# A change to a kernel

A Trainium2 kernel in raw Bass. Each change is traced through the code before it is run; then its result is given, and at the end why.

## The inputs

From the reference program:

~~~python
D_MODEL = 1024
BATCH = 1
SEQ = 128
DEPTH = 1
DEC_BATCH = 1
DEC_SEQ = 1024
PAST_LEN = 128
GRID_W = 64
H_A = 8
N_A = 64
D_A = H_A * N_A
H_B = 8
N_B = 64
D_B = H_B * N_B
LORA_W = 64
LORA_A = 64
LORA_G = 128
D_A_COLS = 3 * D_A + LORA_W + LORA_A + LORA_G
D_IN = D_A_COLS + 3 * D_B
WIN_R = 8
WIN_C = 16
N_EXPERTS = 16
EC_FACTOR = 2
D_EXPERT = 2816
RMS_EPS = 1e-6
GN_EPS = 64e-5
ATTN_SCALE = N_B ** -0.5
NEG_INF = -1e30
kernel_name = 'hybrid_rwkv7_natten_ec_diffusion_step'
_drawn_inputs = setup_inputs
def setup_inputs(seed: int = 0) -> dict:
    key = jax.random.key(seed)
    ks = jax.random.split(key, 40)
    nrm = lambda i, shape, s: jax.random.normal(ks[i], shape, jnp.float32) * s
    return {
        'x_prompt': nrm(0, (BATCH, SEQ, D_MODEL), 1.0),
        'x_sample': nrm(1, (DEC_BATCH, DEC_SEQ, D_MODEL), 1.0),
        'cache_na_k': nrm(2, (DEC_BATCH, DEPTH, PAST_LEN, H_B, N_B), 1.0),
        'cache_na_v': nrm(3, (DEC_BATCH, DEPTH, PAST_LEN, H_B, N_B), 1.0),
        'state_rwkv': nrm(4, (DEC_BATCH, DEPTH, 2, H_A, N_A, N_A), 0.5),
        'c': nrm(5, (DEC_BATCH, D_MODEL), 1.0),
        'c_ctx': nrm(6, (D_MODEL,), 1.0),
        'final_norm_g': 1.0 + nrm(7, (D_MODEL,), 0.05),
        'norm1_g': 1.0 + nrm(8, (DEPTH, D_MODEL), 0.05),
        'norm2_g': 1.0 + nrm(9, (DEPTH, D_MODEL), 0.05),
        'w_mod': nrm(10, (DEPTH, D_MODEL, 6 * D_MODEL), D_MODEL ** -0.5),
        'b_mod': nrm(11, (DEPTH, 6 * D_MODEL), 0.01),
        'w_in': nrm(12, (DEPTH, D_MODEL, D_IN), D_MODEL ** -0.5),
        'mu_prev': jax.random.uniform(ks[13], (DEPTH, D_A_COLS), jnp.float32, 0.0, 0.5),
        'mu_next': jax.random.uniform(ks[14], (DEPTH, D_A_COLS), jnp.float32, 0.0, 0.5),
        'w0': nrm(15, (DEPTH, 2, D_A), 0.5),
        'w_up': nrm(16, (DEPTH, 2, LORA_W, D_A), LORA_W ** -0.5),
        'a0': nrm(17, (DEPTH, 2, D_A), 0.5),
        'a_up': nrm(18, (DEPTH, 2, LORA_A, D_A), LORA_A ** -0.5),
        'g_up': nrm(19, (DEPTH, LORA_G, D_A), LORA_G ** -0.5),
        'k_k': 0.85 + nrm(20, (DEPTH, D_A), 0.05),
        'k_a': 1.0 + nrm(21, (DEPTH, D_A), 0.05),
        'r_k': nrm(22, (DEPTH, H_A, N_A), 0.1),
        'gn_g': 1.0 + nrm(23, (DEPTH, D_A), 0.05),
        'gn_b': nrm(24, (DEPTH, D_A), 0.01),
        'rpb': nrm(25, (DEPTH, H_B, 2 * WIN_R - 1, 2 * WIN_C - 1), 0.1),
        'w_out': nrm(26, (DEPTH, D_MODEL, D_MODEL), D_MODEL ** -0.5),
        'router': nrm(27, (DEPTH, D_MODEL, N_EXPERTS), D_MODEL ** -0.5),
        'e_gate': nrm(28, (DEPTH, N_EXPERTS, D_MODEL, D_EXPERT), D_MODEL ** -0.5),
        'e_up': nrm(29, (DEPTH, N_EXPERTS, D_MODEL, D_EXPERT), D_MODEL ** -0.5),
        'e_down': nrm(30, (DEPTH, N_EXPERTS, D_EXPERT, D_MODEL), D_EXPERT ** -0.5),
    }
def setup_inputs(seed=0):
    import zlib
    import numpy as np
    out = dict(_drawn_inputs(seed))
    spreads = {}
    factors = {'state_rwkv': 6.437, 'b_mod': 2.846, 'gn_g': 2.879, 'gn_b': 23.551, 'rpb': 3.77}
    for name, (base, spread) in spreads.items():
        noise = np.random.default_rng([zlib.crc32(name.encode()), seed]).standard_normal(out[name].shape)
        drawn = base * np.exp(spread * noise) if base else spread * noise
        out[name] = __import__('jax').numpy.asarray(drawn.astype(out[name].dtype))
    for name, factor in factors.items():
        out[name] = (out[name] * factor).astype(out[name].dtype)
    return out
~~~

## The kernel

This version passes the check below. Parts that the changes do not touch are left out, as marked.

~~~python
from contextlib import ExitStack
import concourse.bass as bass
from concourse import mybir
F32 = mybir.dt.float32
BF16 = mybir.dt.bfloat16
I32 = mybir.dt.int32
U32 = mybir.dt.uint32
ALU = mybir.AluOpType
ACT = mybir.ActivationFunctionType
AX = mybir.AxisListType
P = 128
D = 1024
# ... lines 13 to 15 left out
NT = NS + NP
TILES = NT // P
CH = 64
CHUNKS = NT // CH
HEADS = 8
HN = 64
# ... lines 22 to 25 left out
GRID = 64
WR, WC = 8, 16
NE = 16
# ... lines 29 to 37 left out
NEG = -1e30
DECAY = 0.6065306597126334
# ... lines 40 to 46 left out
    at = 32 * (i * P // HALF_TOKENS)
# ... lines 48 to 52 left out
class Chip:
# ... lines 54 to 60 stand in the diff
        self.sems.append(self.nc.alloc_semaphore(name))
        return self.sems[-1]
# ... lines 63 to 70 left out
class Link:
    def __init__(self, eng, sem, chip=None):
        self.eng, self.sem, self.base, self.count, self.chip = eng, sem, 0, 0, chip
    def __call__(self, ins):
        self.count += 1
        ins.then_inc(self.sem, 1)
        if self.chip:
            self.chip.hold(self.eng, self.sem, self.base + self.count)
        else:
            self.eng.wait_ge(self.sem, self.base + self.count)
    def enter(self, i, per):
        self.start, self.per = self.base + self.count, per
        self.base, self.count = i * per + self.start, 0
    def leave(self, times):
        assert self.count == self.per, (self.sem, self.count)
        self.base, self.count = self.start + times * self.per, 0
def rows_view(ap, n, row=0):
    return bass.AP(tensor=ap.tensor, offset=row * P, ap=[[P, n], [1, P]])
def head(K, A):
# ... lines 90 to 93 left out
    TW = 32
    CT = GC // 512
    ctx = ExitStack()
    with ctx:
        def sb(name, shape, dt=F32):
            return K.sb("h_" + name, shape, dt, ctx=ctx)
        def sem(name):
            return K.sem("h_" + name)
# ... lines 102 to 116 left out
        bank = K.bank
# ... lines 118 to 365 left out
def rwkv(K, A):
    nc = K.nc
    ctx = ExitStack()
    LV = 5
    GR = TILES
    STEPS = 2 * GR
# ... lines 372 to 374 left out
    with ctx:
        def sb(name, shape, dt=F32):
            return K.sb("r_" + name, shape, dt, ctx=ctx)
# ... lines 378 to 387 left out
        r, k, v, kk, kds, t0, t1, sig, aa = (sb(n, [P, NT]) for n in
                                             ("r", "k", "v", "kk", "kds", "t0", "t1", "sig", "aa"))
        QR = [sb(f"QR{d}", [P, 2, NT]) for d in range(2)]
        Q, R = [QR[d][:, 0, :] for d in range(2)], [QR[d][:, 1, :] for d in range(2)]
        B, KB = ([sb(f"{n}{d}", [P, NT]) for d in range(2)] for n in "BK")
        mid = sb("mid", [P, 2, 2, CHUNKS])
        e1 = sb("e1", [P, 2, CHUNKS])
        e12 = sb("e12", [P, 2, CHUNKS])
        M = [sb(f"M{i}", [P, 2, 2, 2, 2 * CH]) for i in range(3)]
        TW = [sb(f"TW{i}", [P, 2, 2, 2, CH]) for i in range(2)]
# ... lines 398 to 408 stand in the diff
        w_in = [sem(f"w_in{i}") for i in range(2)]
# ... lines 410 to 430 left out
        mm, m_ok, n0_ok, w0_ok = sem("M_psum"), sem("M_ok"), sem("N0_ok"), sem("W0_ok")
        vps, v_ok = sem("vtok_psum"), sem("vtok_ok")
        tps, tok_ok = sem("tok_psum"), sem("tok_ok")
        kvps, kv_ok = sem("PVKV_psum"), sem("PVKV_ok")
        t0ps, t0_ok, tw_ok = sem("T0_psum"), sem("T0_ok"), sem("TW_ok")
        xps, x_ok, yps = sem("X_psum"), sem("X_ok"), sem("TW_psum")
# ... lines 437 to 442 stand in the diff
            if j > LAST:
                return j if d == 0 else CHUNKS - 1 - (j - LAST - 1)
            return j if d == 0 else LAST - j
        def piece(d, j):
            return slice(chunk_of(d, j) * CH, (chunk_of(d, j) + 1) * CH)
        with nc.Block() as block:
            @block.sync
            def _(sp):
                def gate_weights(p):
                    for d in range(2):
                        sp.dma_start(wup[d][0:HN, :], A["w_up"][0, d, :, p * P:(p + 1) * P]).then_inc(up_in, 16)
                        sp.dma_start(wup[d][HN:P, :], A["a_up"][0, d, :, p * P:(p + 1) * P]).then_inc(up_in, 16)
                    sp.dma_start(gup[:, :], A["g_up"][0, :, p * P:(p + 1) * P]).then_inc(up_in, 16)
                def gate_weights(p):
                    for d in range(2):
                        sp.dma_start(wup[d][0:HN, :], A["w_up"][0, d, :, p * P:(p + 1) * P]).then_inc(up_in, 16)
# ... lines 459 to 498 left out
            def _(pe):
# ... lines 500 to 527 left out
                    return last
# ... lines 529 to 540 stand in the diff
                    full(K.head_ones[:, :], aa, 3).then_inc(bonus_ps, 1)
# ... lines 542 to 544 left out
                def finish_var(p):
                    pe.wait_ge(sqd, p + 1)
                    head_sums(t1, 0).then_inc(var_ps, 1)
# ... lines 548 to 550 left out
                for p in range(PAIRS):
# ... lines 552 to 585 left out
                    gates(1, slice(HN, P)).then_inc(ag_ps, 1)
# ... lines 587 to 594 left out
                    for d in range(2):
                        for hs in HS:
                            last = nc.tensor.matmul(bank[6][hs, d * HN:(d + 1) * HN], ST[hs, d, :], K.idc[hs, :],
# ... lines 598 to 600 left out
                    pe.wait_ge(prep_ok, p + 1)
# ... lines 602 to 648 stand in the diff
                        for d in range(2):
# ... lines 650 to 658 stand in the diff
                            if lev == 1:
                                pe.wait_ge(t0_ok, p * (2 * GR) + 2 * g + d + 1)
# ... lines 661 to 725 stand in the diff
                            for hs in HS:
                                last = nc.tensor.matmul(bank[7][hs, d * CH:(d + 1) * CH], U[hs, d, :],
# ... lines 728 to 738 stand in the diff
                            inverse_start(g)
                            level_X(g, 1)
                        if g:
                            state_Z(j)
# ... lines 743 to 759 stand in the diff
                            level_X(g, 2)
                        if g:
                            state_S(j)
                        if g < GR:
                            level_Y(g, 2)
# ... lines 765 to 790 left out
            def _(act):
# ... lines 792 to 807 left out
                def finish(p):
# ... lines 809 to 811 left out
                    nc.scalar.activation(rs[0:96, :], bank[0][0:96, 0:THIRD], ACT.Sqrt, bias=K.eps[0:96, 2:3],
                                         scale=1.0 / HN).then_inc(root_ok, 1)
                for p in range(PAIRS):
# ... lines 815 to 826 left out
                    def decays(d):
# ... lines 828 to 832 left out
                        nc.scalar.activation(e12[:, d, :], mid[:, d, 1, :], ACT.Exp,
                                             scale=-DECAY).then_inc(exps_ok, 1)
# ... lines 835 to 868 left out
                    nc.scalar.activation(aa[:, :], aa[:, :], ACT.Identity, scale=pv[:, 11:12],
                                         bias=pc[:, 3:4]).then_inc(aff_ok, 1)
                    act.wait_ge(gate_ps, p + 1)
                    full(gate, 3, ACT.Copy).then_inc(gate_ok, 1)
# ... lines 873 to 908 stand in the diff
# ... lines 909 to 926 left out
            def _(pool):
                pool.memset(prow[:, :], 0.0).then_inc(prow_ok, 1)
                for p in range(PAIRS):
                    for d in range(2):
                        pool.wait_ge(exps_ok, p * 2 + (d + 1))
                        pool.wait_ge(shifted, p * 3 + 3)
                        pool.wait_ge(kk_ok, p + 1)
                        nc.gpsimd.tensor_tensor(Q[d][:, :], Q[d][:, :], kk[:, :], ALU.mult)
                        nc.gpsimd.tensor_tensor(R[d][:, :], R[d][:, :], r[:, :], ALU.mult).then_inc(rq_ok, 1)
                    pool.wait_ge(aff_ok, p * 2 + 2)
                    nc.gpsimd.tensor_tensor(kds[:, :], kds[:, :], aa[:, :], ALU.add).then_inc(kds_ok, 1)
            @block.vector
            def _(dve):
# ... lines 940 to 1030 left out
                for p in range(PAIRS):
                    pv, pc = pv2[p % 2], pc2[p % 2]
                    def block(i, out):
# ... lines 1034 to 1074 left out
                    last.then_inc(s_ok, 1)
                    def masked(g, d):
                        dve.wait_ge(mm, p * (2 * GR) + 2 * g + d + 1)
                        V.tensor_tensor(M[g % 3][:, d, :, :, :].rearrange("p i q t -> p (i q) t"),
                                        bank[d][:, :].rearrange("p (n t) -> p n t", t=P),
                                        K.causal[:, d, :, :].rearrange("p q t -> p (q t)").unsqueeze(1)
                                        .broadcast_to([P, 4, P]), ALU.mult).then_inc(m_ok, 1)
                    def inverse_start(g):
                        dve.wait_ge(m_ok, p * (2 * GR) + 2 * g + 2)
                        for d in range(2):
                            last = V.tensor_tensor(N0[:, d, :, :], M[g % 3][:, d, :, 0, 0:CH],
                                                   K.level[:, 1 - d, 0, :].unsqueeze(1).broadcast_to([P, 2, CH]),
                                                   ALU.mult)
# ... lines 1088 to 1099 stand in the diff
                        for d in range(2):
                            dve.wait_ge(yps, p * (2 * GR * LV) + g * (2 * LV) + 2 * (lev - 1) + d + 1)
                            if lev == 1:
                                dve.wait_ge(t0_ok, p * (2 * GR) + 2 * g + d + 1)
# ... lines 1104 to 1118 stand in the diff
                        if j == LAST:
                            return
                        dve.wait_ge(s_ok, p * (STEPS + 1) + j + 1)
                        for d in range(2):
                            c = chunk_of(d, j)
                            last = V.scalar_tensor_tensor(SK[:, d, :], S[:, d, :], e12[:, d, c:c + 1],
                                                          KV[g % 2][:, d, i, :], ALU.mult, ALU.add)
                        last.then_inc(sk_ok, 1)
                    def state_S(j):
                        if j == LAST:
                            dve.wait_ge(ops, p * STEPS + j + 1)
                            dve.wait_ge(s_ok, p * (STEPS + 1) + j + 1)
                            V.memset(S[:, :, :], 0.0).then_inc(s_ok, 1)
                            return
                        n = j + 1 if j < LAST else j
                        dve.wait_ge(sps, p * (STEPS - 1) + n)
# ... lines 1135 to 1141 stand in the diff
                    for d in range(2):
# ... lines 1143 to 1186 left out
def attention(K, A):
    nc = K.nc
    ctx = ExitStack()
    ROWS = NS // GRID
    SLOTS = 2 * WR
# ... lines 1192 to 1199 left out
    NU = len(units)
    ALL = PAIRS * NU
    TURNS = (0, 1, 2, 5)
    HS = [slice(h * HN, (h + 1) * HN) for h in range(2)]
    with ctx:
        def sb(name, shape, dt=F32):
            return K.sb("t_" + name, shape, dt, ctx=ctx)
        def sem(name):
            return K.sem("t_" + name)
# ... lines 1209 to 1211 left out
        vtok = [sb(f"vtok{i}", [P, TILES, P]) for i in range(2)]
# ... lines 1213 to 1222 left out
        bank = K.bank
# ... lines 1224 to 1227 left out
        q_ok, k_ok, v_ok = sem("q_ok"), sem("k_ok"), sem("v_ok")
        kv_st = sem("kv_stored")
        g_chain = sem("pool_chain")
        s_ps, s_ok, m_ok, e_ok = sem("score_psum"), sem("score_ok"), sem("max_ok"), sem("exp_ok")
        r_ok, n_ok, pt_ps, pta_ok, ptv_ok = (sem(n) for n in ("recip_ok", "probs_ok", "PT_psum", "PT_act", "PT_dve"))
        o_ps, o_ok, wo_in = sem("O_psum"), sem("O_ok"), sem("wo_in")
# ... lines 1234 to 1327 left out
                def piece(p, n, chunks):
                    b, c = divmod(n, 3)
                    at, m = PIECES[c]
                    if chunks[0] == 0:
                        if c == 0 and (p or b == 2):
                            pe.wait_ge(w_in[b], 16 * (p + (1 if b == 2 else 0)))
                        if p == 0 and n >= 6:
                            pe.wait_ge(v_ok, n - 5)
                        elif p and n == 0:
                            pe.wait_ge(q_ok, 3 * p)
                            pe.wait_ge(t_ok, 4 * p)
                        elif p and n - 1 in TURNS:
                            pe.wait_ge(t_ok, count(p, 4, TURNS.index(n - 1) + 1))
                        elif p:
                            pe.wait_ge((v_ok, k_ok, q_ok)[(n - 1) // 3], count(p, 3, (n - 1) % 3 + 1))
                    for kc in chunks:
                        last = nc.tensor.matmul(piece_bank(p, n)[:, 0:m], wblk[b][:, kc, :], K.hT[:, kc, at:at + m],
                                                start=(kc == 0), stop=(kc == KD - 1))
                    if chunks[-1] == KD - 1:
                        last.then_inc(proj, 1)
# ... lines 1348 to 1622 left out
def mod_row(K, part, s, n=P):
    return bass.AP(tensor=K.dram["mod_rows"].tensor, offset=(2 * KD * part + s) * P, ap=[[0, n], [2 * P, KD], [1, P]])
def output(K, A):
    nc = K.nc
    ctx = ExitStack()
    with ctx:
        def sb(name, shape, dt=F32):
            return K.sb("o_" + name, shape, dt, ctx=ctx)
        def sem(name):
            return K.sem("o_" + name)
# ... lines 1633 to 1643 left out
        bank = K.bank
        row_in, x_in = sem("rows_in"), [sem(f"x_in{i}") for i in range(2)]
        v_chain, x2_ok, sq_ok, ms_ok, rt_ok, h2_ok = (sem(n) for n in ("dve_chain", "x2", "sumsq", "meansq", "root", "h2"))
# ... lines 1647 to 1653 stand in the diff
            def store(sp, i):
# ... lines 1655 to 1661 left out
            def _(sp):
                sp.dma_start(router[:, :, :], A["router"].rearrange("l (k p) e -> p (l k) e", p=P))\
                  .then_inc(router_in, 16)
                for i in (2, 3):
                    sp.dma_start(xt[i % 2][:, :], A["x_sample"][0, i * P:(i + 1) * P, :]).then_inc(x_in[i % 2], 16)
                sp.dma_start(s2[:, 0, :], K.first_s2).then_inc(row_in, 16)
                sp.dma_start(sh2[:, 0, :], K.first_sh2).then_inc(row_in, 16)
                sp.dma_start(s2[:, 1, :], mod_row(K, SC2, 1)).then_inc(row_in, 16)
                sp.dma_start(sh2[:, 1, :], mod_row(K, SH2, 1)).then_inc(row_in, 16)
                for i in range(TILES):
                    if 2 <= i < TILES - 2:
                        sp.wait_ge(x2_ok, i + 1)
                        src = A["x_sample"][0, (i + 2) * P:(i + 3) * P, :] if i + 2 < 8 else A["x_prompt"][0, :, :]
                        sp.dma_start(xt[i % 2][:, :], src).then_inc(x_in[i % 2], 16)
                    store(sp, i)
                for i in range(2):
                    sp.wait_ge(h2_st[i], 16 * len(range(i, TILES, 2)))
                sp.wait_ge(z_st, 16 * TILES)
# ... lines 1680 to 1689 stand in the diff
                    if i - 2 >= AHEAD:
# ... lines 1691 to 1735 left out
            def _(act):
# ... lines 1737 to 1773 left out
            def _(dve):
# ... lines 1775 to 1801 left out
                def normed(i):
# ... lines 1803 to 1810 left out
                    scale, shift = (K.first_s2, K.first_sh2) if i < 3 else (s2[:, s, :], sh2[:, s, :])
# ... lines 1812 to 1830 left out
def topk(K, A):
    nc = K.nc
    ctx = ExitStack()
    A_, B_, Q_ = slice(0, NE), slice(32, 32 + NE), slice(64, 64 + NE)
    with ctx:
# ... lines 1836 to 1848 stand in the diff
                sp.dma_start(K.dram["idxq"][:, :], idx[Q_, 0:CAPP]).then_inc(listed, 16)
                sp.dma_start(K.dram["gateq"][:, :], val[Q_, 0:CAPP]).then_inc(listed, 16)
                sp.wait_ge(listed, 32)
                for dst, name in ((K.idxq, "idxq"), (K.gateq, "gateq")):
                    sp.dma_start(dst[:, :], bass.AP(tensor=K.dram[name].tensor, offset=0, ap=[[1, P], [P, 2]]),
                                 allow_slow_non_contiguous=True).then_inc(loaded, 16)
                sp.wait_ge(loaded, 32)
            @block.vector
            def _(dve):
# ... lines 1858 to 1870 left out
                V.tensor_copy(lists[:, :, :], K.bank[0][:, 0:2 * P].rearrange("p (j n) -> p j n", j=2)[:, :, 0:LANES])\
                 .then_inc(lists_ok, 1)
                dve.wait_ge(lists_ok, 1)
                V.tensor_copy(K.idxp[:, :], lists[0:CAPP, 0, Q_])
                V.tensor_copy(K.gatep[:, :], lists[0:CAPP, 1, Q_])
                dve.wait_ge(swapped, 1)
# ... lines 1877 to 1881 left out
                link(V.tensor_tensor(first[:, :], apart[:, :], other[:, 0, :], ALU.add))
                link(V.tensor_copy(K.idx[:, :], first[:, :]))
            @block.tensor
            def _(pe):
                pe.wait_ge(picked, 1)
                for j, src in enumerate((idxf, val)):
# ... lines 1888 to 1894 stand in the diff
    ctx = ExitStack()
# ... lines 1896 to 1900 left out
    with ctx:
        def sb(name, shape, dt=F32):
            return K.sb("e_" + name, shape, dt, ctx=ctx)
        def sem(name):
            return K.sem("e_" + name)
# ... lines 1906 to 1919 left out
        bank = K.bank
# ... lines 1921 to 1925 left out
        d_ps, ya_ok, yv_ok, y_ps, s_ok = (sem(n) for n in ("down_psum", "yT_act", "yT_dve", "y_psum", "y_scaled"))
# ... lines 1927 to 2323 left out
def trunk(nc, A):
    ctx = ExitStack()
    with ctx:
        K = Chip(nc, ctx)
# ... lines 2328 to 2331 left out
        K.ident = K.sb("ident", [P, P])
        K.eps = K.sb("eps", [P, 3])
        K.vecT = K.sb("vecT", [P, V_ROWS])
# ... lines 2335 to 2341 stand in the diff
        K.gatep = K.sb("gatep", [CAPP, NE])
        K.idxq = K.sb("idxq", [P, 2], U32)
        K.gateq = K.sb("gateq", [P, 2])
# ... lines 2345 to 2354 left out
                K.idc = K.sb("idc", [P, CH], ctx=scan)
# ... lines 2356 to 2383 left out
def kernel(**inputs):
# ... lines 2385 to 2389 left out
    for name in _INS:
        a = np.ascontiguousarray(inputs[name])
        arrays["in_" + name] = a
        A[name] = nc.dram_tensor("in_" + name, a.shape, mybir.dt.from_np(a.dtype), kind="ExternalInput").ap()
    for name, shape in _OUTS:
        A[name] = nc.dram_tensor("out_" + name, shape, F32, kind="ExternalOutput").ap()
# ... lines 2396 to 2398 left out
~~~

## The check

Each version is built for the chip and then run in the instruction-level simulator with its race detector on. The run must end, and the outputs must be finite and agree with the reference within bounds. A version can fail by a data race, a semaphore race, a deadlock, NaN or inf, wrong values, a read of memory that it has not written, or a refusal by the build. The simulator fills memory that was never written with NaN and refuses most reads of bytes that still belong to an earlier tile.

## Change 1, to the kernel above

~~~diff
--- before.py
+++ after.py
@@ -54,7 +54,8 @@
     def __init__(self, nc, ctx):
         self.nc, self.ctx, self.dram, self.sems = nc, ctx, {}, []
         self.passed = nc.alloc_semaphore("passed")
-        self.bank = [ctx.enter_context(nc.psum_tensor(f"bank{i}", [P, 512], F32)) for i in range(8)]
+        self.psum = ctx.enter_context(nc.psum_tensor("banks", [P, 8, 512], F32))
+        self.bank = [self.psum[:, i, :] for i in range(8)]
     def sb(self, name, shape, dt=F32, ctx=None):
         return (ctx or self.ctx).enter_context(self.nc.sbuf_tensor(name, shape, dt))
     def sem(self, name):
@@ -398,11 +399,15 @@
         X = sb("X", [P, 2, 2, CH])
         N0 = sb("N0", [P, 2, 2, CH])
         tok = [sb(f"tok{i}", [P, 2, 2, 2, CH]) for i in range(2)]
-        vtok = sb("vtok", [P, CHUNKS, HN])
+        vtok = [sb(f"vtok{d}", [P, CHUNKS, HN]) for d in range(2)]
+        W0 = sb("W0", [P, 2, CH])
         PV = [sb(f"PV{i}", [P, 2, 2, HN]) for i in range(2)]
         KV = [sb(f"KV{i}", [P, 2, 2, HN]) for i in range(2)]
         Z, U, S, SK, ST = (sb(n, [P, 2, HN]) for n in ("Z", "U", "S", "SK", "ST"))
         HS = [slice(h * HN, (h + 1) * HN) for h in range(2)]
+        VBANKS = ((16, 18, (4, 6), 0), (0, 8, (2, 5), 0), (8, 16, (7, 3), 0))
+        T_AT, W_AT = (P, 2 * P), (2 * P, 2 * P)
+        FAR = [[HS[h ^ d] for h in range(2)] for d in range(2)]
         bank = K.bank
         def sem(name):
             return K.sem("r_" + name)
@@ -437,6 +442,7 @@
         zps, z_ok, ups, u_ok = sem("Z_psum"), sem("Z_ok"), sem("U_psum"), sem("U_ok")
         ops, o_ok = sem("Y_psum"), sem("Y_ok")
         sps, sk_ok, s_ok = sem("S_psum"), sem("SK_ok"), sem("S_ok")
+        sr_ps = sem("SR_psum")
         w_in_v = A["w_in"].rearrange("l (k p) n -> p (l k) n", p=P)
         NTW = 2 * LV
         def chunk_of(d, j):
@@ -529,12 +535,12 @@
                 pe.wait_ge(rawd, 1)
                 def finish_first(p):
                     pe.wait_ge(s_ok, p * (STEPS + 1) + STEPS + 1)
+                    pe.wait_ge(tw_ok, p * (GR * NTW) + GR * NTW)
                     for d in range(2):
                         for hs in HS:
                             last = nc.tensor.matmul(bank[6][hs, d * HN:(d + 1) * HN], S[hs, d, :], K.idc[hs, :],
                                                     start=True, stop=True)
                     last.then_inc(st_t, 1)
-                    pe.wait_ge(tw_ok, p * (GR * NTW) + GR * NTW)
                     pe.wait_ge(kv_ok, p * GR + GR)
                     pe.wait_ge(bonus_in, p + 1)
                     pe.wait_ge(o_ok, p * STEPS + STEPS)
@@ -602,47 +608,52 @@
                     pe.wait_ge(rq_ok, p * 2 + 2)
                     pe.wait_ge(rawd, p * 3 + 4)
                     pe.wait_ge(gate_ok, p + 1)
-                    def M_products(g, d):
+                    def M_products(g):
                         for i in range(2):
-                            at = piece(d, 2 * g + i)
-                            for q, src in enumerate((B[d], KB[d])):
-                                for hs in HS:
-                                    last = nc.tensor.matmul(bank[d][hs, (2 * i + q) * P:(2 * i + q + 1) * P],
-                                                            src[hs, at], QR[d][hs, :, at], start=True, stop=True)
-                        last.then_inc(mm, 1)
+                            for q in range(2):
+                                for d in range(2):
+                                    at, src = piece(d, 2 * g + i), (B[d], KB[d])[q]
+                                    for h in range(2):
+                                        last = nc.tensor.matmul(bank[d][FAR[d][h], (2 * i + q) * P:(2 * i + q + 1) * P],
+                                                                src[HS[h], at], QR[d][HS[h], :, at],
+                                                                start=True, stop=True)
+                                    if i and q:
+                                        last.then_inc(mm, 1)
                     def v_major():
-                        for b, c0, c1 in ((2, 0, 8), (3, 8, 16), (7, 16, 18)):
+                        for c0, c1, banks, at in VBANKS:
                             for c in range(c0, c1):
-                                for hs in HS:
-                                    last = nc.tensor.matmul(bank[b][hs, (c - c0) * HN:(c - c0 + 1) * HN],
-                                                            v[hs, c * CH:(c + 1) * CH], K.idc[hs, :],
-                                                            start=True, stop=True)
-                            last.then_inc(vps, 1)
+                                n = c - c0 + at
+                                for d in range(2):
+                                    for h in range(2):
+                                        last = nc.tensor.matmul(bank[banks[d]][FAR[d][h], n * HN:(n + 1) * HN],
+                                                                v[HS[h], c * CH:(c + 1) * CH], K.idc[HS[h], :],
+                                                                start=True, stop=True)
+                                    if c == c1 - 1:
+                                        last.then_inc(vps, 1)
                     def tok_major(g):
-                        pe.wait_ge(m_ok, p * (2 * GR) + 2 * min(g + 1, GR - 1) + 1)
-                        for d in range(2):
-                            for i in range(2):
-                                for q, src in enumerate((B[d], KB[d])):
-                                    for hs in HS:
-                                        n = 4 * d + 2 * i + q
-                                        last = nc.tensor.matmul(bank[0][hs, n * CH:(n + 1) * CH],
-                                                                src[hs, piece(d, 2 * g + i)], K.idc[hs, :],
+                        pe.wait_ge(m_ok, p * (2 * GR) + 2 * min(g + 1, GR - 1) + 2)
+                        for i in range(2):
+                            for q in range(2):
+                                for d in range(2):
+                                    n, src = 2 * i + q, (B[d], KB[d])[q]
+                                    for h in range(2):
+                                        last = nc.tensor.matmul(bank[d][FAR[d][h], n * CH:(n + 1) * CH],
+                                                                src[HS[h], piece(d, 2 * g + i)], K.idc[HS[h], :],
                                                                 start=True, stop=True)
                         last.then_inc(tps, 1)
                     def PV_KV(g):
                         pe.wait_ge(tok_ok, p * GR + g + 1)
-                        pe.wait_ge(v_ok, p * 3 + 3)
+                        pe.wait_ge(v_ok, p * 6 + 6)
                         pe.wait_ge(m_ok, p * (2 * GR) + 2 * min(g + 1, GR - 1) + 2)
-                        for d in range(2):
-                            for i in range(2):
-                                c, n = chunk_of(d, 2 * g + i), 2 * d + i
-                                for hs in HS:
-                                    nc.tensor.matmul(bank[1][hs, n * HN:(n + 1) * HN], M[g % 3][hs, d, i, 1, 0:CH],
-                                                     vtok[hs, c, :], start=True, stop=True)
-                                for hs in HS:
-                                    last = nc.tensor.matmul(bank[1][hs, 256 + n * HN:256 + (n + 1) * HN],
-                                                            tok[g % 2][hs, d, i, 1, :], vtok[hs, c, :],
-                                                            start=True, stop=True)
+                        for i in range(2):
+                            for q in range(2):
+                                for d in range(2):
+                                    c, n = chunk_of(d, 2 * g + i), 4 + 2 * q + i
+                                    for h in range(2):
+                                        f = FAR[d][h]
+                                        last = nc.tensor.matmul(bank[d][HS[h], n * HN:(n + 1) * HN],
+                                                                tok[g % 2][f, d, i, 1, :] if q else M[g % 3][f, d, i, 1, 0:CH],
+                                                                vtok[d][f, c, :], start=True, stop=True)
                         last.then_inc(kvps, 1)
                     def inverse_start(g):
                         pe.wait_ge(w0_ok, p * GR + g + 1)
@@ -650,9 +661,15 @@
                             if g:
                                 pe.wait_ge(tw_ok, p * (GR * NTW) + g * NTW - 1 + d)
                             for i in range(2):
-                                for hs in HS:
-                                    last = nc.tensor.matmul(bank[4 + d][hs, i * CH:(i + 1) * CH], TW[g % 2][hs, d, 1, i, :],
-                                                            K.idc[hs, :], start=True, stop=True)
+                                for h in range(2):
+                                    f = FAR[d][h]
+                                    at = T_AT[d] + i * CH
+                                    last = nc.tensor.matmul(bank[6 if d else 4][f, at:at + CH],
+                                                            W0[f, i, :] if d else TW[g % 2][f, d, 1, i, :],
+                                                            K.idc[f, :], start=True, stop=True)
+                                    if d:
+                                        last = nc.tensor.matmul(bank[5][HS[h], at:at + CH], K.idc[f, :], W0[f, i, :],
+                                                                start=True, stop=True)
                             last.then_inc(t0ps, 1)
                     def level_X(g, lev):
                         for d in range(2):
@@ -661,65 +678,82 @@
                             else:
                                 pe.wait_ge(tw_ok, p * (GR * NTW) + g * NTW + 2 * (lev - 2) + d + 1)
                             for i in range(2):
-                                for hs in HS:
-                                    last = nc.tensor.matmul(bank[2 + d][hs, i * CH:(i + 1) * CH],
-                                                            M[g % 3][hs, d, i, 0, 0:CH], TW[g % 2][hs, d, 0, i, :],
+                                for h in range(2):
+                                    f = FAR[d][h]
+                                    last = nc.tensor.matmul(bank[4 + d][HS[h], i * CH:(i + 1) * CH],
+                                                            M[g % 3][f, d, i, 0, 0:CH], TW[g % 2][f, d, 0, i, :],
                                                             start=True, stop=True)
                             last.then_inc(xps, 1)
                     def level_Y(g, lev):
                         for d in range(2):
                             pe.wait_ge(x_ok, p * (2 * GR * LV) + g * (2 * LV) + 2 * (lev - 1) + d + 1)
-                            for i in range(2):
+                            def T_part(i):
+                                for h in range(2):
+                                    at = T_AT[d] + i * CH
+                                    nc.tensor.matmul(bank[4 + d][FAR[d][h], at:at + CH],
+                                                     TW[g % 2][HS[h], d, 1, i, :], X[HS[h], d, i, :],
+                                                     start=True, stop=True)
+                            def W_part(i):
+                                for hs in HS:
+                                    at = W_AT[d] + i * CH
+                                    last = nc.tensor.matmul(bank[6 if d else 4][hs, at:at + CH], X[hs, d, i, :],
+                                                            TW[g % 2][hs, d, 1, i, :], start=True, stop=True)
+                                return last
+                            if lev < LV:
+                                T_part(0)
+                            if d:
+                                W_part(0)
                                 if lev < LV:
-                                    for hs in HS:
-                                        nc.tensor.matmul(bank[4 + d][hs, i * CH:(i + 1) * CH],
-                                                         TW[g % 2][hs, d, 1, i, :], X[hs, d, i, :],
-                                                         start=True, stop=True)
-                                for hs in HS:
-                                    last = nc.tensor.matmul(bank[4 + d][hs, P + i * CH:P + (i + 1) * CH], X[hs, d, i, :],
-                                                            TW[g % 2][hs, d, 1, i, :],
-                                                            start=True, stop=True)
-                            last.then_inc(yps, 1)
+                                    T_part(1)
+                            else:
+                                if lev < LV:
+                                    T_part(1)
+                                W_part(0)
+                            W_part(1).then_inc(yps, 1)
                     def state_Z(j):
-                        g, i = divmod(j, 2)
                         pe.wait_ge(s_ok, p * (STEPS + 1) + j + 1)
+                        if j == 0:
+                            pe.wait_ge(v_ok, p * 6 + 6)
                         for d in range(2):
                             for hs in HS:
-                                last = nc.tensor.matmul(bank[6][hs, d * HN:(d + 1) * HN], QR[d][hs, 0, piece(d, j)],
+                                last = nc.tensor.matmul(bank[2][hs, d * HN:(d + 1) * HN], QR[d][hs, 0, piece(d, j)],
                                                         S[hs, d, :], start=True, stop=True)
                         last.then_inc(zps, 1)
-                        if j == 0:
-                            pe.wait_ge(v_ok, p * 3 + 3)
-                        else:
+                        if j:
                             pe.wait_ge(o_ok, p * STEPS + j)
-                        for d in range(2):
-                            for hs in HS:
-                                nc.tensor.matmul(bank[7][hs, d * CH:(d + 1) * CH], S[hs, d, :],
-                                                 QR[d][hs, 1, piece(d, j)], start=(d == 0), stop=False,
-                                                 skip_group_check=True)
-                        for d in range(2):
-                            for hs in HS:
-                                nc.tensor.matmul(bank[7][hs, d * CH:(d + 1) * CH], vtok[hs, chunk_of(d, j), :],
-                                                 M[g % 3][hs, d, i, 1, CH:P], start=False, stop=False,
-                                                 skip_group_check=True)
+                        for h in range(2):
+                            last = nc.tensor.matmul(bank[7][FAR[1][h], CH:P], S[HS[h], 1, :], QR[1][HS[h], 1, piece(1, j)],
+                                                    start=True, stop=False, skip_group_check=True)
+                        last.then_inc(sr_ps, 1)
                     def state_U(j):
                         g, i = divmod(j, 2)
                         pe.wait_ge(z_ok, p * STEPS + j + 1)
                         if i == 0:
                             pe.wait_ge(tw_ok, p * (GR * NTW) + (g + 1) * NTW)
                         for d in range(2):
+                            for h in range(2):
+                                last = nc.tensor.matmul(bank[2 + d][FAR[d][h], P:P + HN],
+                                                        TW[g % 2][HS[h], d, 1, i, :], Z[HS[h], d, :],
+                                                        start=True, stop=True)
+                        last.then_inc(ups, 1)
+                        pe.wait_ge(sr_ps, p * STEPS + j + 1)
+                        for hs in HS:
+                            nc.tensor.matmul(bank[7][hs, 0:CH], S[hs, 0, :], QR[0][hs, 1, piece(0, j)],
+                                             start=False, stop=False, skip_group_check=True)
+                        for d in range(2):
                             for hs in HS:
-                                last = nc.tensor.matmul(bank[6][hs, P + d * HN:P + (d + 1) * HN],
-                                                        TW[g % 2][hs, d, 1, i, :], Z[hs, d, :], start=True, stop=True)
-                        last.then_inc(ups, 1)
+                                nc.tensor.matmul(bank[7][hs, d * CH:(d + 1) * CH], vtok[d][hs, chunk_of(d, j), :],
+                                                 M[g % 3][hs, d, i, 1, CH:P], start=False, stop=False,
+                                                 skip_group_check=True)
                     def state_S(j):
                         g, i = divmod(j, 2)
                         pe.wait_ge(u_ok, p * STEPS + j + 1)
                         if j != LAST:
                             for d in range(2):
-                                for hs in HS:
-                                    last = nc.tensor.matmul(bank[6][hs, 2 * P + d * HN:2 * P + (d + 1) * HN],
-                                                            tok[g % 2][hs, d, i, 0, :], U[hs, d, :],
+                                for h in range(2):
+                                    f = FAR[d][h]
+                                    last = nc.tensor.matmul(bank[2 + d][HS[h], P + HN:2 * P],
+                                                            tok[g % 2][f, d, i, 0, :], U[f, d, :],
                                                             start=True, stop=True)
                             last.then_inc(sps, 1)
                         for d in range(2):
@@ -728,11 +762,11 @@
                                                         M[g % 3][hs, d, i, 0, CH:P], start=False, stop=(d == 1),
                                                         skip_group_check=True)
                         last.then_inc(ops, 1)
-                    for d in range(2):
-                        M_products(0, d)
+                    M_products(0)
                     pe.wait_ge(shifted, p * 3 + 4)
+                    pe.wait_ge(s_ok, p * (STEPS + 1) + 1)
                     v_major()
-                    pe.wait_ge(v_ok, p * 3 + 2)
+                    pe.wait_ge(v_ok, p * 6 + 3)
                     for g in range(GR + 1):
                         j = 2 * (g - 1)
                         if g < GR:
@@ -743,17 +777,12 @@
                         if g + 1 < GR:
                             if g:
                                 pe.wait_ge(tok_ok, p * GR + g)
-                            else:
-                                pe.wait_ge(m_ok, p * (2 * GR) + 1)
-                            M_products(g + 1, 0)
-                        if g < GR:
-                            level_Y(g, 1)
-                        if g + 1 < GR:
-                            if g:
                                 pe.wait_ge(kv_ok, p * GR + g)
                             else:
                                 pe.wait_ge(m_ok, p * (2 * GR) + 2)
-                            M_products(g + 1, 1)
+                            M_products(g + 1)
+                        if g < GR:
+                            level_Y(g, 1)
                         if g:
                             state_U(j)
                         if g < GR:
@@ -873,36 +902,42 @@
                     block_piece(2, 1)
                     block_piece(2, 2)
                     def v_major():
-                        for i, (b, c0, c1) in enumerate(((2, 0, 8), (3, 8, 16), (7, 16, 18))):
-                            act.wait_ge(vps, p * 3 + i + 1)
-                            nc.scalar.activation(vtok[:, c0:c1, :].rearrange("p c n -> p (c n)"),
-                                                 bank[b][:, 0:(c1 - c0) * HN], ACT.Copy).then_inc(v_ok, 1)
+                        for i, (c0, c1, banks, at) in enumerate(VBANKS):
+                            for d in (0, 1):
+                                act.wait_ge(vps, p * 6 + 2 * i + d + 1)
+                                nc.scalar.activation(vtok[d][:, c0:c1, :].rearrange("p c n -> p (c n)"),
+                                                     bank[banks[d]][:, at * HN:(at + c1 - c0) * HN], ACT.Copy)\
+                                  .then_inc(v_ok, 1)
                     def inverse_start(g):
                         for d in range(2):
                             act.wait_ge(t0ps, p * (2 * GR) + 2 * g + d + 1)
+                            if d:
+                                nc.scalar.activation(TW[g % 2][:, 1, 1, :, :].rearrange("p i t -> p (i t)"),
+                                                     bank[5][:, T_AT[1]:T_AT[1] + P], ACT.Copy)
                             nc.scalar.activation(TW[g % 2][:, d, 0, :, :].rearrange("p i t -> p (i t)"),
-                                                 bank[4 + d][:, 0:P], ACT.Copy).then_inc(t0_ok, 1)
+                                                 bank[6 if d else 4][:, T_AT[d]:T_AT[d] + P], ACT.Copy).then_inc(t0_ok, 1)
                     def state_U(j):
                         act.wait_ge(ups, p * STEPS + j + 1)
-                        nc.scalar.activation(U[:, :, :].rearrange("p d n -> p (d n)"), bank[6][:, P:2 * P], ACT.Copy,
-                                             scale=-1.0).then_inc(u_ok, 1)
+                        nc.scalar.activation(U[:, :, :], K.psum[:, 2:4, P:P + HN], ACT.Copy, scale=-1.0).then_inc(u_ok, 1)
                     def state_Y(j):
                         act.wait_ge(ops, p * STEPS + j + 1)
                         nc.scalar.activation(t0[:, piece(0, j)], bank[7][:, 0:CH], ACT.Copy)
-                        nc.scalar.activation(t1[:, piece(1, j)], bank[7][:, CH:P], ACT.Copy).then_inc(o_ok, 1)
+                        for h in range(2):
+                            last = nc.scalar.activation(t1[HS[h], piece(1, j)], bank[7][FAR[1][h], CH:P], ACT.Copy)
+                        last.then_inc(o_ok, 1)
                     def tok_major(g):
                         act.wait_ge(tps, p * GR + g + 1)
-                        nc.scalar.activation(tok[g % 2][:, :, :, :, :].rearrange("p d i q t -> p (d i q t)"),
-                                             bank[0][:, :], ACT.Copy).then_inc(tok_ok, 1)
+                        nc.scalar.activation(tok[g % 2][:, :, :, :, :].rearrange("p d i q t -> p d (i q t)"),
+                                             K.psum[:, 0:2, 0:2 * P], ACT.Copy).then_inc(tok_ok, 1)
                     def PV_KV(g):
                         act.wait_ge(kvps, p * GR + g + 1)
-                        nc.scalar.activation(PV[g % 2][:, :, :, :].rearrange("p d i n -> p (d i n)"),
-                                             bank[1][:, 0:256], ACT.Copy)
+                        nc.scalar.activation(PV[g % 2][:, :, :, :].rearrange("p d i n -> p d (i n)"),
+                                             K.psum[:, 0:2, 2 * P:3 * P], ACT.Copy)
                         for d in range(2):
                             for i in range(2):
-                                c, n = chunk_of(d, 2 * g + i), 2 * d + i
+                                c, n = chunk_of(d, 2 * g + i), 6 + i
                                 last = nc.scalar.activation(KV[g % 2][:, d, i, :],
-                                                            bank[1][:, 256 + n * HN:256 + (n + 1) * HN], ACT.Copy,
+                                                            bank[d][:, n * HN:(n + 1) * HN], ACT.Copy,
                                                             scale=e12[:, d, c:c + 1])
                         last.then_inc(kv_ok, 1)
                     v_major()
@@ -1088,12 +1123,13 @@
                         last.then_inc(n0_ok, 1)
                         dve.wait_ge(n0_ok, p * GR + g + 1)
                         for d in range(2):
-                            last = V.tensor_tensor(TW[g % 2][:, d, 1, :, :], N0[:, d, :, :], eye, ALU.add)
+                            out = W0[:, :, :] if d else TW[g % 2][:, d, 1, :, :]
+                            last = V.tensor_tensor(out, N0[:, d, :, :], eye, ALU.add)
                         last.then_inc(w0_ok, 1)
                     def level(g, lev):
                         for d in range(2):
                             dve.wait_ge(xps, p * (2 * GR * LV) + g * (2 * LV) + 2 * (lev - 1) + d + 1)
-                            V.tensor_tensor(X[:, d, :, :], bank[2 + d][:, 0:P].rearrange("p (i t) -> p i t", t=CH),
+                            V.tensor_tensor(X[:, d, :, :], bank[4 + d][:, 0:P].rearrange("p (i t) -> p i t", t=CH),
                                             K.level[:, d, lev, :].unsqueeze(1).broadcast_to([P, 2, CH]), ALU.mult)\
                              .then_inc(x_ok, 1)
                     def added(g, lev):
@@ -1104,15 +1140,20 @@
                             else:
                                 dve.wait_ge(tw_ok, p * (GR * NTW) + g * NTW + 2 * (lev - 2) + d + 1)
                             a = 0 if lev < LV else 1
-                            V.tensor_tensor(TW[g % 2][:, d, a:2, :, :].rearrange("p a i t -> p (a i t)"),
-                                            TW[g % 2][:, d, a:2, :, :].rearrange("p a i t -> p (a i t)"),
-                                            bank[4 + d][:, a * P:2 * P], ALU.add).then_inc(tw_ok, 1)
+                            if lev == LV:
+                                both = bank[6 if d else 4][:, W_AT[d]:W_AT[d] + P].unsqueeze(1)
+                            elif d:
+                                both = K.psum[:, 5:7, W_AT[1]:W_AT[1] + P]
+                            else:
+                                both = bank[4][:, T_AT[0]:T_AT[0] + 2 * P].rearrange("p (a t) -> p a t", a=2)
+                            tw = TW[g % 2][:, d, a:2, :, :].rearrange("p a i t -> p a (i t)")
+                            V.tensor_tensor(tw, tw, both, ALU.add).then_inc(tw_ok, 1)
                     def state_Z(j):
                         g, i = divmod(j, 2)
                         dve.wait_ge(zps, p * STEPS + j + 1)
                         if i == 0:
                             dve.wait_ge(kv_ok, p * GR + g + 1)
-                        V.tensor_tensor(Z[:, :, :], bank[6][:, 0:P].rearrange("p (d n) -> p d n", n=HN),
+                        V.tensor_tensor(Z[:, :, :], bank[2][:, 0:P].rearrange("p (d n) -> p d n", n=HN),
                                         PV[g % 2][:, :, i, :], ALU.add).then_inc(z_ok, 1)
                     def state_ahead(j):
                         g, i = divmod(j, 2)
@@ -1135,7 +1176,7 @@
                         dve.wait_ge(sk_ok, p * (STEPS - 1) + n)
                         for d in range(2):
                             c = chunk_of(d, j)
-                            last = V.scalar_tensor_tensor(S[:, d, :], bank[6][:, 2 * P + d * HN:2 * P + (d + 1) * HN],
+                            last = V.scalar_tensor_tensor(S[:, d, :], bank[2 + d][:, P + HN:2 * P],
                                                           e12[:, d, c:c + 1], SK[:, d, :], ALU.mult, ALU.add)
                         last.then_inc(s_ok, 1)
                     eye = K.idc[:, :].unsqueeze(1).broadcast_to([P, 2, CH])
@@ -1647,7 +1688,7 @@
         o_ps, h_ps, hta_ok, htv_ok, l_ps, max_ok, exp_ok, aff_ok, at_ps, at_ok = (
             sem(n) for n in ("out_psum", "h2T_psum", "h2T_act", "h2T_dve", "logit_psum", "max", "exp", "aff", "affT_psum",
                              "affT"))
-        blank_ok, swap_chain = sem("affinities_blank"), sem("swap_chain")
+        blank_ok = sem("affinities_blank")
         h2_st, z_st = [sem(f"h2_stored{i}") for i in range(2)], sem("x2_stored")
         x2 = K.x2
         with nc.Block() as block:
@@ -1680,10 +1721,6 @@
             @block.gpsimd
             def _(pool):
                 pool.memset(K.affT[:, :], -1.0).then_inc(blank_ok, 1)
-                link = Link(pool, swap_chain)
-                link(pool.memset(K.swap[:, :], 0.0))
-                link(pool.affine_select(out=K.swap[:, :], in_=K.swap[:, :], compare_op=ALU.not_equal, fill=1.0,
-                                        base=1 - P, pattern=[[1, P]], channel_multiplier=1))
             @block.tensor
             def _(pe):
                 def product(i, j):
@@ -1836,13 +1873,20 @@
         val = K.sb("k_val", [LANES, CAP], ctx=ctx)
         idx = K.sb("k_idx", [LANES, CAP], U32, ctx=ctx)
         idxf = K.sb("k_idxf", [LANES, CAP], ctx=ctx)
+        swap = K.sb("k_swap", [P, P], ctx=ctx)
         lists = K.sb("k_lists", [P, 2, LANES], ctx=ctx)
         first = K.sb("k_first", [P, NE], ctx=ctx)
         apart = K.sb("k_apart", [P, NE], ctx=ctx)
         chain, picked, turned = K.sem("k_chain"), K.sem("k_picked"), K.sem("k_turned")
         prompt_ok, listed, loaded = K.sem("k_prompt_ok"), K.sem("k_listed"), K.sem("k_loaded")
-        lists_ok, swapped = K.sem("k_lists_ok"), K.sem("k_swapped")
+        lists_ok, swapped, swap_ok = K.sem("k_lists_ok"), K.sem("k_swapped"), K.sem("k_swap_ok")
         with nc.Block() as block:
+            @block.gpsimd
+            def _(pool):
+                link = Link(pool, swap_ok)
+                link(pool.memset(swap[:, :], 0.0))
+                link(pool.affine_select(out=swap[:, :], in_=swap[:, :], compare_op=ALU.not_equal, fill=1.0,
+                                        base=1 - P, pattern=[[1, P]], channel_multiplier=1))
             @block.sync
             def _(sp):
                 sp.wait_ge(prompt_ok, 1)
@@ -1888,7 +1932,8 @@
                     last = nc.tensor.transpose(K.bank[0][:, j * P:j * P + LANES], src[:, :], K.ident[0:LANES, 0:LANES])
                 last.then_inc(turned, 1)
                 pe.wait_ge(lists_ok, 1)
-                nc.tensor.matmul(K.bank[1][:, 0:2 * NE], K.swap[:, :], lists[:, :, B_], start=True, stop=True)\
+                pe.wait_ge(swap_ok, 2)
+                nc.tensor.matmul(K.bank[1][:, 0:2 * NE], swap[:, :], lists[:, :, B_], start=True, stop=True)\
                     .then_inc(swapped, 1)
 def experts(K, A):
     nc = K.nc
@@ -2335,7 +2380,6 @@
         K.modT = K.sb("modT", [P, 16, 2])
         K.s1 = K.sb("s1", [P, KD, 2])
         K.affT = K.sb("affT", [LANES, HALF_TOKENS])
-        K.swap = K.sb("swap", [P, P])
         K.idx = K.sb("idx", [P, NE], U32)
         K.idxp = K.sb("idxp", [CAPP, NE], U32)
         K.gate = K.sb("gate", [P, NE])
~~~

### Trace

1. The hunks in order.
 - Chip: eight PSUM tensors become one `banks` [P, 8, 512]; `K.bank[i]` becomes a view.
 - rwkv buffers: `vtok` becomes two, `W0` is new, with tables `VBANKS`, `T_AT`, `W_AT`, `FAR` and semaphore `sr_ps`.
 - PE `finish_first`: the `tw_ok` wait moves before the bank 6 writes.
 - PE products: `M_products`, `v_major` and `tok_major` write banks 0 and 1, or the `VBANKS` pairs, at `FAR` partitions; `PV_KV` writes banks 0 and 1 at `HS[h]` from operands at `FAR`.
 - PE inverse: banks 4, 5, 6.
 - PE state: Z in bank 2, U and S in banks 2 and 3, output in bank 7.
 - PE main loop: new waits `s_ok` and `v_ok, p * 6 + 3`; `M_products(g + 1)` is called once.
 - ACT: evacuations follow the new banks.
 - DVE: `W0`, X from bank 4+d, `both`, Z from bank 2, S from bank 2+d.
 - output/topk/trunk: `K.swap` becomes a local `swap`, built in topk under `swap_ok`.

2. The PSUM allocation is 8 × 512 × 4 = 16 KiB per partition, the whole of PSUM, as before. `K.psum[:, 2:4, P:P + HN]` takes partitions from dim 0 and steps 512 elements later, which stays in the partition and reaches the next bank. Legal for ACT and DVE reads; SBUF grows by roughly 5 KiB.

3. Do the halves still match for d=1? `M_products` puts head h at half h^1. `level_X` contracts `M[f]` with `TW[f, d, 0]` into `HS[h]`, so X is native. T0 sits in bank 6 at f, hence in `TW[..., 1, 0]` at the far half. W0 is moved to the native half by `K.idc[f, :]` as stationary operand into bank 5. `T_part` writes bank 5 at `FAR`, `W_part` bank 6 native. `both` takes `K.psum[:, 5:7, 256:384]`: T, then W, matching a=0,1. For d=0 bank 4 columns 128:384 give T, then W. The layout agrees.

4. Do row tiles collide in one bank and quadrant? Bank 5 always pairs row half h with output half h^1: the W0 move, `level_X`, `T_part` and v_major d=1. Bank 6 `W_part` and T0 pair equal halves; v_major there pairs opposite halves, but `v_ok` +3 includes the ACT read of bank 6, so those matmuls are complete. Banks 1 and 3 pair opposite halves throughout; bank 2 pairs equal halves.

5. Bank 7 mixes pairings. `state_Z` writes `bank[7][FAR[1][h], CH:P]` with start=True and increments `sr_ps`; `state_U` waits `sr_ps, p * STEPS + j + 1` before writing equal halves. For j=0 that is 1, for j=1 it is 2, and one increment per step matches. The start=True pair covers all four quadrants and clears the bits of the whole bank, so start=False on columns 0:64 overwrites, as the Trainium skill's PSUM page states. For d=1 the later terms use `vtok[1][hs]` and `U[hs, 1]`, which hold the other head, as the seed does. `state_Y` swaps back into `t1[HS[h]]`. Closed.

6. Levels now share bank 4+d between X and T. After `level_X`, DVE reads X and `x_ok` gates `level_Y(d)`; `yps` gates `added`, and `tw_ok` gates the next `level_X(d)`. For g=1, inverse_start waits `tw_ok` at 10-1+0=9 for bank 4 and 10 for banks 5 and 6. The last level increments in the order d=0, d=1, so both counts are exact. At g=0 there is no such wait; the guard must come from v_major's waits.

7. The v_major count. ACT increments `v_ok` in this order for p=0:
 - 1: bank 4 (chunks 16 to 17)
 - 2: bank 6
 - 3: bank 2 (chunks 0 to 7)
 - 4: bank 5
 - 5: bank 7
 - 6: bank 3.
 PE then executes `pe.wait_ge(v_ok, p * 6 + 3)`, so banks 4, 6 and 2 have been read; banks 5, 7 and 3 may not have been.

8. Which of those is touched next? `inverse_start(0)` follows directly. It waits `w0_ok` ≥ 1, skips the `if g` wait, writes bank 4 at 128:256 for d=0, then for d=1 writes bank 6 at 256:384 and `bank[5][HS[h], at:at + CH]` with at = 256 and 320. ACT's fourth copy reads `bank[5][:, 0:512]`, all partitions, including columns 256:384. Does anything order that read before this write?

9. Candidate orderings. `w0_ok` comes from DVE after `m_ok` and `n0_ok`, which follow `mm` from `M_products(0)`; that chain carries no wait on ACT's fourth copy. `t0_ok` comes later in ACT's queue, but PE waits for it only in `level_X(0, 1)`, after the bank 5 write. `state_Z(0)` and `PV_KV` wait for `v_ok` +6, also later. The fourth copy's sole increment is `v_ok` to 4. The printed code therefore leaves PE's write and ACT's read of bank 5 unordered. If they overlap, the page calls it a bank collision; if the write is early, `vtok[1]` chunks 4 and 5 get W0 data.

10. The same happens for p=1: the wait is 9, while bank 5's read yields 10. Banks 7 and 3 are safe: the first write there is in `state_Z(0)` or `state_U(0)`, after +6.

11. Remaining places. `M_products(g + 1)` waits `kv_ok` of g, which covers banks 0 and 1 both halves; for g=0 `m_ok` 2. `tok_major` waits for both masks, `PV_KV` for `tok_ok`. U's read of banks 2 and 3 is closed by `u_ok`; S's by `s_ok`. `W0` is rewritten only after DVE has passed `t0_ok` of d=1. `swap` gets two chained writes and PE waits `swap_ok` 2; DVE's `swapped` is unchanged.

12. Weighing: no other fault appears, values and operands agree, and the waits form no cycle. The one fault is present on every pair: a count of 3 where bank 5 needs 4. A race detector that asks for an ordering should report PE's write against ACT's read on bank 5 before any values are compared. The forecast is a data race.

Verdict before the run: it fails with a data race (chance of passing: 5 in 100).

### Result

The version failed with a data race.

~~~text
PsumBankConflict: PSUM bank conflict (core 0): PE WRITE(banks) and the earlier Activation READ(banks) both use PSUM bank 5, partitions 0-31, and nothing orders them: the earlier instruction is Activation instruction #109 and engine PE is only synchronized with Activation instructions through #108.
Prior Instruction I-11156 : ACT Activation wait:S[r_vtok_psum]>=4 out=[dt.float32@r_vtok1_set:[[1152, 128], [1, 512]]] in=[dt.float32@banks_set+2560:[[4096, 128], [1, 512]], 0, 1, 0] func=ActivationFunctionType.Copy  update:S[r_vtok_ok]++1
Current Instruction I-1065 :  PE Matmult out=[dt.float32@banks_set+2816:[[4096, 64], [1, 64]]] in=[dt.float32@r_W0_set+8192:[[128, 64], [1, 64]], dt.float32@idc_set+4096:[[64, 64], [1, 64]]] start_tensor_calc=True stop_tensor_calc=True tile_size=(64, 64) tile_position=(64, 0) 
~~~

## Trying a fix

Steps 7 to 9 found this fault. The message's Activation instruction #109 waits for `r_vtok_psum` 4 and reads bank 5 into `vtok[1]`, raising `v_ok` to 4. PE is synchronized only through #108, the copy behind count 3, when the `W0` matmul writes bank 5. The wait needs 4.

~~~diff
--- before.py
+++ after.py
@@ -767,5 +767,5 @@
                     pe.wait_ge(s_ok, p * (STEPS + 1) + 1)
                     v_major()
-                    pe.wait_ge(v_ok, p * 6 + 3)
+                    pe.wait_ge(v_ok, p * 6 + 4)
                     for g in range(GR + 1):
                         j = 2 * (g - 1)
~~~

Count 4 is raised by the copy of bank 5 itself, and ACT raises `v_ok` six times a pair, so p * 6 + 4 orders that read before `inverse_start(0)` on every pair. The four copies need only `vps` 1 to 4, which PE has issued before the wait, so no cycle arises. Banks 7 and 3 are first rewritten after count 6. The remaining risk is a second fault elsewhere in this large change, hidden so far by the early stop. Chance of passing: 84 in 100.

The patched version passed the check.

The run confirms that count 4 orders the bank 5 copy before the `W0` product and that the check finds no second fault behind it; the patched version was not run on a chip. The patch cures the fault and keeps the whole change. The wait stands before the loop, so the d=0 products of `inverse_start(0)` in bank 4 also wait for bank 5's copy. No other place needs mending.

## Why change 1 failed

Of one engine's copies, a count wait releases only those up to and including the copy that raises the semaphore to that count, here in the order of `VBANKS`. The rule comes from the message and from the Trainium skill's PSUM page: two engines may not touch one bank and quadrant at once. By that page overlap on a chip brings an error and wrong data. Before the change, `p * 3 + 2` covered banks 2 and 3 for `level_X`, while the inverse had banks 4 and 5 apart from the v major products.

The trace in hindsight. The forecast was right, and steps 7 to 9, which hold, decided it. Step 10's counts for p=1, 9 against 10, recount as well. Step 9's claim that the `w0_ok` chain carries no wait on the fourth copy rested partly on left-out DVE lines; the message confirms it for this pair. The patched version settles, for the simulator only, that banks 3 and 7 are ordered before their next writes, and that the opposite-half products, the shared bank 7 and the moved `swap` hold.

To carry over. When a change reassigns PSUM banks or reorders the copies out of them, list which bank each increment of the copy semaphore releases, and compare that with the first write to each bank after the wait, first loop trip included.
